# A change to a kernel

A Trainium2 kernel in Tile. Each change is traced through the code before it is run; then its result is given, and at the end why.

## The reference

~~~python
import math
import jax, jax.numpy as jnp
from jax import lax
import numpy as np
D_MODEL = 2048
BATCH = 1
SEQ = 256
DEPTH = 2
N_MIXERS = 2
N_HEADS = 8
HEAD_DIM_QK = 128
HEAD_DIM_V = 256
Q_BLOCK = 128
D_RNN = D_MODEL
N_RNN_BLOCKS = 8
RNN_BLOCK = D_RNN // N_RNN_BLOCKS
CONV_WIDTH = 4
RG_C = 8.0
D_FF = 4 * D_MODEL
D_PLE = 256
N_ATTN = (DEPTH + 1) // 2
N_REC = DEPTH // 2
EPS = 1e-6
kernel_name = 'hybrid_diffattn_rglru_sqrelu_ple'
def rmsnorm(x, g):
    xf = x.astype(jnp.float32)
    y = xf * lax.rsqrt(jnp.mean(xf * xf, axis=-1, keepdims=True) + EPS)
    return (y * g.astype(jnp.float32)).astype(x.dtype)
def lambda_init(layer_idx):
    return 0.8 - 0.6 * math.exp(-0.3 * layer_idx)
def diff_attention(xn, w_qkv, g_q, g_k, lam_q1, lam_k1, lam_q2, lam_k2, g_sub, w_o, lam0):
    B, S, _ = xn.shape
    nq = N_HEADS * 2 * HEAD_DIM_QK
    qkv = xn @ w_qkv
    q, k, v = jnp.split(qkv, [nq, 2 * nq], axis=-1)
    q = rmsnorm(q.reshape(B, S, N_HEADS, 2, HEAD_DIM_QK), g_q)
    k = rmsnorm(k.reshape(B, S, N_HEADS, 2, HEAD_DIM_QK), g_k)
    v = v.reshape(B, S, N_HEADS, HEAD_DIM_V)
    lam = (jnp.exp(jnp.sum(lam_q1.astype(jnp.float32) * lam_k1.astype(jnp.float32)))
           - jnp.exp(jnp.sum(lam_q2.astype(jnp.float32) * lam_k2.astype(jnp.float32)))
           + lam0)
    slopes = jnp.exp2(-8.0 * jnp.arange(1, N_HEADS + 1, dtype=jnp.float32) / N_HEADS)
    scale = HEAD_DIM_QK ** -0.5
    n_blk = S // Q_BLOCK
    qb = q.reshape(B, n_blk, Q_BLOCK, N_HEADS, 2, HEAD_DIM_QK).transpose(1, 0, 2, 3, 4, 5)
    k_pos = jnp.arange(S)
    def block(args):
        q_blk, start = args
        s = jnp.einsum('bqhcd,bkhcd->bhcqk', q_blk, k,
                       preferred_element_type=jnp.float32) * scale
        q_pos = start + jnp.arange(Q_BLOCK)
        dist = (q_pos[:, None] - k_pos[None, :]).astype(jnp.float32)
        s = s - slopes[None, :, None, None, None] * dist
        s = jnp.where(dist >= 0, s, -jnp.inf)
        pr = jax.nn.softmax(s, axis=-1)
        attn = pr[:, :, 0] - lam * pr[:, :, 1]
        return jnp.einsum('bhqk,bkhd->bqhd', attn, v,
                          preferred_element_type=jnp.float32)
    o = lax.map(block, (qb, jnp.arange(n_blk) * Q_BLOCK))
    o = o.transpose(1, 0, 2, 3, 4).reshape(B, S, N_HEADS, HEAD_DIM_V)
    o = rmsnorm(o, g_sub) * (1.0 - lam0)
    return o.reshape(B, S, N_HEADS * HEAD_DIM_V).astype(xn.dtype) @ w_o
def rglru_block(xn, w_in, conv_w, conv_b, w_ga, b_ga, w_gx, b_gx, lam, w_o):
    B, S, _ = xn.shape
    u = xn @ w_in
    gate, xr = jnp.split(u, 2, axis=-1)
    y = jax.nn.gelu(gate, approximate=True)
    xc = lax.conv_general_dilated(
        xr, conv_w[:, None, :].astype(xr.dtype), window_strides=(1,),
        padding=[(CONV_WIDTH - 1, 0)], dimension_numbers=('NWC', 'WIO', 'NWC'),
        feature_group_count=D_RNN) + conv_b
    xb = xc.reshape(B, S, N_RNN_BLOCKS, RNN_BLOCK)
    r = jax.nn.sigmoid((jnp.einsum('bsni,nij->bsnj', xb, w_ga).reshape(B, S, D_RNN)
                        + b_ga).astype(jnp.float32))
    ig = jax.nn.sigmoid((jnp.einsum('bsni,nij->bsnj', xb, w_gx).reshape(B, S, D_RNN)
                         + b_gx).astype(jnp.float32))
    log_a = -RG_C * r * jax.nn.softplus(-lam.astype(jnp.float32))
    a = jnp.exp(log_a)
    b = jnp.sqrt(-jnp.expm1(2.0 * log_a)) * (ig * xc.astype(jnp.float32))
    def combine(left, right):
        a1, b1 = left
        a2, b2 = right
        return a1 * a2, a2 * b1 + b2
    _, h = lax.associative_scan(combine, (a, b), axis=1)
    return (h.astype(xn.dtype) * y) @ w_o
def sqrelu_mlp(xn, w_up, w_down):
    return jnp.square(jax.nn.relu(xn @ w_up)) @ w_down
def setup_inputs(seed: int = 0) -> dict:
    key = jax.random.key(seed)
    ks = jax.random.split(key, 32)
    f32 = jnp.float32
    D, H, DK, DV = D_MODEL, N_HEADS, HEAD_DIM_QK, HEAD_DIM_V
    def nrm(k, shape, scale):
        return jax.random.normal(k, shape, f32) * scale
    def gain(k, shape):
        return 1.0 + 0.05 * jax.random.normal(k, shape, f32)
    a_c = jax.random.uniform(ks[20], (N_REC, D_RNN), f32, 0.9, 0.999)
    s = a_c ** (1.0 / RG_C)
    lam_rec = jnp.log(s) - jnp.log1p(-s)
    return {
        'x': jax.random.normal(ks[0], (BATCH, SEQ, D), f32),
        'p': jax.random.normal(ks[1], (DEPTH, BATCH, SEQ, D_PLE), f32),
        'g_mix': gain(ks[2], (DEPTH, D)),
        'g_mlp': gain(ks[3], (DEPTH, D)),
        'g_ple': gain(ks[4], (DEPTH, D)),
        'w_qkv': nrm(ks[5], (N_ATTN, D, 4 * H * DK + H * DV), D ** -0.5),
        'g_q': gain(ks[6], (N_ATTN, DK)),
        'g_k': gain(ks[7], (N_ATTN, DK)),
        'lam_q1': nrm(ks[8], (N_ATTN, DK), 0.1),
        'lam_k1': nrm(ks[9], (N_ATTN, DK), 0.1),
        'lam_q2': nrm(ks[10], (N_ATTN, DK), 0.1),
        'lam_k2': nrm(ks[11], (N_ATTN, DK), 0.1),
        'g_sub': gain(ks[12], (N_ATTN, DV)),
        'w_o_attn': nrm(ks[13], (N_ATTN, H * DV, D), (H * DV) ** -0.5),
        'w_in_rec': nrm(ks[14], (N_REC, D, 2 * D_RNN), D ** -0.5),
        'conv_w': nrm(ks[15], (N_REC, CONV_WIDTH, D_RNN), CONV_WIDTH ** -0.5),
        'conv_b': nrm(ks[16], (N_REC, D_RNN), 0.01),
        'w_gate_a': nrm(ks[17], (N_REC, N_RNN_BLOCKS, RNN_BLOCK, RNN_BLOCK), RNN_BLOCK ** -0.5),
        'b_gate_a': nrm(ks[18], (N_REC, D_RNN), 0.01),
        'w_gate_x': nrm(ks[19], (N_REC, N_RNN_BLOCKS, RNN_BLOCK, RNN_BLOCK), RNN_BLOCK ** -0.5),
        'b_gate_x': nrm(ks[21], (N_REC, D_RNN), 0.01),
        'lam_rec': lam_rec,
        'w_o_rec': nrm(ks[22], (N_REC, D_RNN, D), D_RNN ** -0.5),
        'w_up': nrm(ks[23], (DEPTH, D, D_FF), D ** -0.5),
        'w_down': nrm(ks[24], (DEPTH, D_FF, D), D_FF ** -0.5),
        'w_ple_proj': nrm(ks[25], (DEPTH, D_PLE, D), D_PLE ** -0.5),
        'w_ple_gate': nrm(ks[26], (DEPTH, D, D), D ** -0.5),
    }
def reference(x, p, g_mix, g_mlp, g_ple, w_qkv, g_q, g_k, lam_q1, lam_k1, lam_q2,
              lam_k2, g_sub, w_o_attn, w_in_rec, conv_w, conv_b, w_gate_a, b_gate_a,
              w_gate_x, b_gate_x, lam_rec, w_o_rec, w_up, w_down, w_ple_proj,
              w_ple_gate):
    h = x
    for i in range(DEPTH):
        xn = rmsnorm(h, g_mix[i])
        j = i // N_MIXERS
        if i % N_MIXERS == 0:
            mix = diff_attention(xn, w_qkv[j], g_q[j], g_k[j], lam_q1[j], lam_k1[j],
                                 lam_q2[j], lam_k2[j], g_sub[j], w_o_attn[j],
                                 lambda_init(i))
        else:
            mix = rglru_block(xn, w_in_rec[j], conv_w[j], conv_b[j], w_gate_a[j],
                              b_gate_a[j], w_gate_x[j], b_gate_x[j], lam_rec[j],
                              w_o_rec[j])
        h = h + mix
        h = h + sqrelu_mlp(rmsnorm(h, g_mlp[i]), w_up[i], w_down[i])
        ple_gate = jax.nn.sigmoid(rmsnorm(h, g_ple[i]) @ w_ple_gate[i])
        h = h + ple_gate * (p[i] @ w_ple_proj[i])
    return h
_drawn_inputs = setup_inputs
def setup_inputs(seed=0):
    import zlib
    import numpy as np
    out = dict(_drawn_inputs(seed))
    spreads = {}
    factors = {'g_ple': 7.817, 'conv_b': 4.552, 'b_gate_a': 64.0, 'b_gate_x': 30.094}
    for name, (base, spread) in spreads.items():
        noise = np.random.default_rng([zlib.crc32(name.encode()), seed]).standard_normal(out[name].shape)
        drawn = base * np.exp(spread * noise) if base else spread * noise
        out[name] = __import__('jax').numpy.asarray(drawn.astype(out[name].dtype))
    for name, factor in factors.items():
        out[name] = (out[name] * factor).astype(out[name].dtype)
    return out
~~~

## The kernel

This version passes the check below.

~~~python
import math
from contextlib import ExitStack
import concourse.bass as bass
import concourse.tile as tile
from concourse import mybir
from concourse.masks import make_identity
from concourse._compat import with_exitstack
F32 = mybir.dt.float32
F32R = mybir.dt.float32r
AF = mybir.ActivationFunctionType
ALU = mybir.AluOpType
AX = mybir.AxisListType
ENG = mybir.EngineType
PSUM = bass.MemoryType.PSUM
P = 128
D = 2048
SEQ = 256
NT = SEQ // P
NH = 8
DK = 128
DV = 256
DFF = 4 * D
DPLE = 256
NB = 512
EPS = 1e-6
KT_D = D // P
KC = 4
SK = 2
W_RAW = 3
W_SPLIT = 4
GW_AT = 3
GELU_C = math.sqrt(2.0 / math.pi)
NEG = -3.0e38
def lambda_init(i):
    return 0.8 - 0.6 * math.exp(-0.3 * i)
class Chunk:
    def __init__(self, src, nk):
        self.nk, self.raw, self.pre = nk, None, None
        self.pieces = [(lambda raw: raw[:, :nk], src)]
class Sub:
    own = None
    def __init__(self, chunk, k0):
        self.chunk, self.k0, self.hi, self.lo = chunk, k0, None, None
class Group:
    def __init__(self, w, k0, nk, n0, lhs, evict, flip=False):
        self.lhs, self.evict, self.nk, self.flip, self.subs, self.pre = lhs, evict, nk, flip, [], {}
        for c in range(0, nk, KC):
            n = min(KC, nk - c)
            r0 = (k0 + c) * P
            src = w[r0 : r0 + n * P, n0 : n0 + NB].rearrange("(c p) n -> p c n", p=P)
            ch = Chunk(src, n)
            self.subs += [Sub(ch, s) for s in range(0, n, SK)]
@with_exitstack
def trunk_kernel(ctx: ExitStack, tc, a, out):
    nc = tc.nc
    cp = ctx.enter_context(tc.tile_pool(name="cp", bufs=1))
    wraw = ctx.enter_context(tc.tile_pool(name="wraw", bufs=W_RAW))
    wsp = ctx.enter_context(tc.tile_pool(name="wsp", bufs=W_SPLIT))
    xp = ctx.enter_context(tc.tile_pool(name="xp", bufs=2))
    wk = ctx.enter_context(tc.tile_pool(name="wk", bufs=2))
    def t4(shape, dtype=F32):
        return wk.tile(shape, dtype, tag="t4", name="t4", bufs=3)
    def v4(shape, dtype=F32):
        return wk.tile(shape, dtype, tag="v4", name="v4", bufs=2)
    def t2(shape, dtype=F32):
        return wk.tile(shape, dtype, tag="t2", name="t2", bufs=3)
    def t1(shape, dtype=F32):
        return wk.tile(shape, dtype, tag="t1", name="t1", bufs=3)
    def big(shape, dtype=F32):
        return wk.tile(shape, dtype, tag="big", name="big", bufs=4)
    sm = ctx.enter_context(tc.tile_pool(name="sm", bufs=4))
    ps_acc = ctx.enter_context(tc.tile_pool(name="ps_acc", bufs=6, space=PSUM))
    ps_tp = ctx.enter_context(tc.tile_pool(name="ps_tp", bufs=2, space=PSUM))
    def psum(shape):
        return ps_acc.tile(shape, F32, tag="acc", name="acc")
    x = a["x"][0]
    p = a["p"]
    o_v = out[0].rearrange("(t p) d -> p t d", p=P)
    state = {"tick": 0}
    pending = []
    def defer(delay, fn):
        pending.append((state["tick"] + delay, len(pending), fn))
    def run_due(everything=False):
        while True:
            due = [e for e in pending if everything or e[0] <= state["tick"]]
            if not due:
                return
            for e in due:
                pending.remove(e)
                e[2]()
    h = cp.tile([P, NT, D], F32, name="h")
    x_v = x.rearrange("(t p) d -> p t d", p=P)
    def load_x(c0, n):
        nc.sync.dma_start(h[:, :, c0 : c0 + n], x_v[:, :, c0 : c0 + n])
    ident = cp.tile([P, P], F32, name="ident")
    make_identity(nc, ident)
    mhalf = cp.tile([P, 8], F32, name="mhalf")
    nc.gpsimd.memset(mhalf, -0.5)
    rows_g = t1([P, P])
    rows_a = t1([P, P])
    rows_b = t1([P, P])
    def vec_rows(v):
        return v.rearrange("l (c q) -> (l c) q", q=P)
    def load_rows(rows, names, queue=nc.gpsimd):
        at = 0
        for nm in names:
            v = vec_rows(a[nm]) if nm != "conv_w" else vec_rows(a[nm][0])
            queue.dma_start(rows[at : at + v.shape[0]], v)
            at += v.shape[0]
        return at
    def columns(rows, cols):
        n = cols.shape[1]
        tp = ps_tp.tile([P, NB], F32, name="tp")
        nc.tensor.transpose(tp[:, :n], rows[:n], ident[:n, :n])
        nc.vector.tensor_copy(cols, tp[:, :n])
    G_MIX, G_MLP, G_PLE = 0, 32, 64
    ng, na, nv = 32, 68, 128
    cols_g = cp.tile([P, ng], F32, name="cols_g")
    cols_a = cp.tile([P, na], F32, name="cols_a")
    cols_b = cp.tile([P, nv], F32, name="cols_b")
    load_rows(rows_g, ("g_mix",), nc.scalar)
    warm = sm.tile([P, 8], F32, name="warm", bufs=1)
    def gain(i):
        return cols_g[:, i : i + 1] if i < ng else cols_a[:, i - ng : i - ng + 1]
    g_sub = cols_a[:, 66:68]
    conv_w = cols_b[:, 0:64]
    conv_b = cols_b[:, 64:80]
    b_ga = cols_b[:, 80:96]
    b_gx = cols_b[:, 96:112]
    lam_r = cols_b[:, 112:128]
    LAM0 = lambda_init(0)
    gqs = cp.tile([P, 1], F32, name="gqs")
    gks = cols_a[:, 65:66]
    gss = cp.tile([P, 2], F32, name="gss")
    neg_lam = cp.tile([P, 1], F32, name="neg_lam")
    mtab = cp.tile([P, NT, SEQ], F32, name="mtab")
    def const_loads():
        load_rows(rows_a, ("g_mlp", "g_ple", "g_q", "g_k", "g_sub"))
        load_rows(rows_b, ("conv_w", "conv_b", "b_gate_a", "b_gate_x", "lam_rec"))
    def const_columns():
        columns(rows_a, cols_a)
        columns(rows_b, cols_b)
        nc.vector.tensor_scalar_mul(gqs, cols_a[:, 64:65], DK**-0.5)
        nc.vector.tensor_scalar_mul(gss, g_sub, 1.0 - LAM0)
    def lam_setup():
        lamv = t2([P, 4, DK])
        for i, nm in enumerate(("lam_q1", "lam_k1", "lam_q2", "lam_k2")):
            nc.gpsimd.dma_start(lamv[:, i], a[nm][0].partition_broadcast(P))
        def finish():
            lamm = t1([P, 2, DK])
            nc.vector.tensor_tensor(lamm, lamv[:, 0::2], lamv[:, 1::2], op=ALU.mult)
            lams = sm.tile([P, 2], F32, name="lams", bufs=1)
            nc.vector.tensor_reduce(lams, lamm, axis=AX.X, op=ALU.add)
            lame = sm.tile([P, 2], F32, name="lame", bufs=1)
            nc.scalar.activation(lame, lams, AF.Exp)
            nc.vector.tensor_tensor(neg_lam, lame[:, 1:2], lame[:, 0:1], op=ALU.subtract)
            nc.vector.tensor_scalar(neg_lam, neg_lam, LAM0, None, op0=ALU.subtract)
        defer(4, finish)
    def mask_setup():
        nc.gpsimd.iota(
            mtab, pattern=[[-P, NT], [1, SEQ]], base=0, channel_multiplier=-1, allow_small_or_imprecise_dtypes=True
        )
        nc.gpsimd.affine_select(
            mtab, mtab, pattern=[[P, NT], [-1, SEQ]], compare_op=ALU.is_ge, fill=NEG, base=0, channel_multiplier=1
        )
    sp8 = cp.tile([P, 16], F32, name="sp8")
    nsp8 = cp.tile([P, 16], F32, name="nsp8")
    def softplus_setup():
        def t(nm):
            return sm.tile([P, 16], F32, name=nm, bufs=1)
        neg, ab, u, s, s2, acc, ser = (t("sf" + c) for c in "nausqce")
        nc.vector.tensor_scalar_mul(neg, lam_r, -1.0)
        nc.vector.tensor_tensor(ab, lam_r, neg, op=ALU.max)
        nc.scalar.activation(u, ab, AF.Exp, scale=-1.0)
        nc.vector.tensor_scalar_add(s, u, 2.0)
        nc.vector.reciprocal(s, s)
        nc.vector.tensor_tensor(s, s, u, op=ALU.mult)
        nc.vector.tensor_tensor(s2, s, s, op=ALU.mult)
        nc.vector.tensor_scalar(acc, s2, 1.0 / 19, 1.0 / 17, op0=ALU.mult, op1=ALU.add)
        for d in (15, 13, 11, 9, 7, 5, 3, 1):
            nc.vector.tensor_tensor(acc, acc, s2, op=ALU.mult)
            nc.vector.tensor_scalar_add(acc, acc, 1.0 / d)
        nc.vector.scalar_tensor_tensor(ser, in0=acc, scalar=2.0, in1=s, op0=ALU.mult, op1=ALU.mult)
        nc.vector.scalar_tensor_tensor(ser, in0=neg, scalar=0.0, in1=ser, op0=ALU.max, op1=ALU.add)
        nc.vector.tensor_scalar_mul(sp8, ser, 8.0)
        nc.vector.tensor_scalar_mul(nsp8, ser, -8.0)
    def mm3(ps, lh, ll, rh, rl, start, stop):
        nc.tensor.matmul(ps, lhsT=lh, rhs=rh, start=start, stop=False)
        nc.tensor.matmul(ps, lhsT=lh, rhs=rl, start=False, stop=False)
        nc.tensor.matmul(ps, lhsT=ll, rhs=rh, start=False, stop=stop)
    def split(hi, lo, src):
        nc.scalar.copy(hi, src)
        nc.vector.tensor_tensor(lo, src, hi.bitcast(F32), op=ALU.subtract)
    def split_scaled(hi, lo, src, scale):
        nc.scalar.activation(hi, src, AF.Copy, scale=scale)
        nc.vector.scalar_tensor_tensor(lo, in0=src, scalar=scale, in1=hi.bitcast(F32), op0=ALU.mult, op1=ALU.subtract)
    def rstd(ss, n, width, name):
        m = sm.tile([P, n], F32, name=name + "_m")
        nc.gpsimd.tensor_scalar(m, ss, 1.0 / width, EPS, op0=ALU.mult, op1=ALU.add)
        r = sm.tile([P, n], F32, name=name + "_r")
        nc.gpsimd.tensor_tensor(r, m, mhalf[:, :n], op=ALU.pow)
        return r
    def x32(shape):
        return xp.tile(shape, F32R, tag="x32", name="x32")
    class Operand:
        def __init__(self, hi, lo):
            self.hi, self.lo = hi, lo
        def lhs(self, kt, t):
            return self.hi[:, kt, t * P : (t + 1) * P], self.lo[:, kt, t * P : (t + 1) * P]
    class Wide(Operand):
        def __init__(self):
            self.both = x32([P, KT_D, 2, SEQ])
            self.hi, self.lo = self.both[:, :, 0], self.both[:, :, 1]
    class Norm(Wide):
        def __init__(self, gcol):
            super().__init__()
            self.g = gcol
            self.ss = sm.tile([P, NT, D // NB], F32, name="n_ss", bufs=2)
            self.r = self.r2 = None
        def stat(self, nb):
            for t in range(NT):
                junk = t2([P, NB])
                nc.scalar.activation(
                    junk, h[:, t, nb * NB : (nb + 1) * NB], AF.Square, accum_out=self.ss[:, t, nb : nb + 1]
                )
            if nb == D // NB - 1:
                tot = sm.tile([P, NT], F32, name="n_tot", bufs=2)
                nc.vector.tensor_reduce(tot, self.ss, axis=AX.X, op=ALU.add)
                self.r = rstd(tot, NT, D, "n")
                self.r2 = sm.tile([P, NT], F32, name="n_r2", bufs=2)
                nc.gpsimd.tensor_tensor(self.r2, self.r, self.r, op=ALU.mult)
        def transpose(self, nb, b):
            tp = ps_tp.tile([P, 2, SEQ], F32, name="tp")
            k0 = nb * 4 + b * 2
            for i in range(2):
                for t in range(NT):
                    nc.tensor.transpose(
                        tp[:, i, t * P : (t + 1) * P], h[:, t, (k0 + i) * P : (k0 + i + 1) * P], ident
                    )
            for i in range(2):
                split_scaled(self.hi[:, k0 + i], self.lo[:, k0 + i], tp[:, i], gain(self.g + k0 + i))
        def rt(self, t):
            return self.r[:, t : t + 1]
        def feed(self, nb):
            self.stat(nb)
            for b in range(2):
                defer(1 + b, lambda b=b: self.transpose(nb, b))
    def stream(groups):
        subs = [s for g in groups for s in g.subs]
        chunks = []
        for s in subs:
            if not chunks or chunks[-1] is not s.chunk:
                chunks.append(s.chunk)
        cidx = {id(c): i for i, c in enumerate(chunks)}
        done = {"load": 0, "split": 0}
        def load_to(i):
            while done["load"] < min(i + 1, len(chunks)):
                c = chunks[done["load"]]
                c.raw = wraw.tile([P, KC, NB], F32, name="w_raw")
                if c.pre is not None:
                    c.pre()
                for dst, src in c.pieces:
                    if callable(src):
                        src()
                    else:
                        nc.sync.dma_start(dst(c.raw), src)
                done["load"] += 1
        def split_to(i):
            while done["split"] < min(i + 1, len(subs)):
                s = subs[done["split"]]
                load_to(cidx[id(s.chunk)])
                if s.own is not None:
                    s.own(s)
                else:
                    s.hi = wsp.tile([P, SK, NB], F32R, name="w_hi")
                    s.lo = wsp.tile([P, SK, NB], F32R, name="w_lo")
                    split(s.hi, s.lo, s.chunk.raw[:, s.k0 : s.k0 + SK])
                done["split"] += 1
        j = 0
        for g in groups:
            acc = [psum([P, NB]) for _ in range(4 if g.flip else NT)]
            kt = 0
            for i, s in enumerate(g.subs):
                load_to(cidx[id(s.chunk)] + W_RAW - 1)
                if i in g.pre:
                    g.pre[i](split_to)
                split_to(j + W_SPLIT - 1)
                j += 1
                if s.own is not None:
                    continue
                if g.flip:
                    x = g.lhs()
                    for f in range(4):
                        fs = slice(f * P, (f + 1) * P)
                        for kk in range(SK):
                            k = kt + kk
                            parts = [
                                (acc[f][:, :SEQ], s.lo[:, kk, fs], x.hi[:, k]),
                                (acc[f], s.hi[:, kk, fs], x.both[:, k].rearrange("p a t -> p (a t)")),
                            ]
                            if k == 0:
                                parts.reverse()
                            for n, (o, lh, rh) in enumerate(parts):
                                nc.tensor.matmul(
                                    o, lhsT=lh, rhs=rh, start=k == 0 and n == 0, stop=k == g.nk - 1 and n == 1
                                )
                else:
                    for t in range(NT):
                        for kk in range(SK):
                            k = kt + kk
                            lh, ll = g.lhs(k, t)
                            mm3(acc[t], lh, ll, s.hi[:, kk], s.lo[:, kk], k == 0, k == g.nk - 1)
                kt += SK
                state["tick"] += 1
                run_due()
            g.evict(acc)
        run_due(everything=True)
    groups = []
    pT = {}
    def p_setup(l):
        p_sb = t2([P, NT, DPLE])
        nc.gpsimd.dma_start(p_sb, p[l, 0].rearrange("(t q) d -> q t d", q=P))
        pT[l] = Operand(*(wk.tile([P, 2, SEQ], F32R, name="pT" + c, bufs=1) for c in "hl"))
        def transpose():
            tp = ps_tp.tile([P, 2, SEQ], F32, name="tp")
            for k in range(2):
                for t in range(NT):
                    nc.tensor.transpose(tp[:, k, t * P : (t + 1) * P], p_sb[:, t, k * P : (k + 1) * P], ident)
            split(pT[l].hi, pT[l].lo, tp)
        defer(4, transpose)
    n0 = Norm(G_MIX)
    attnT = [[big([P, 4, 3, P], F32R) for _ in range(2)] for _ in range(2)]
    qk = {}
    def qk_evict(which, hp):
        def evict(acc):
            qn = t4([P, NT, NB])
            for t in range(NT):
                nc.scalar.activation(qn[:, t], acc[t], AF.Copy, scale=n0.rt(t))
            ss = sm.tile([P, NT * 4], F32, name="q_ss")
            for t in range(NT):
                sq = t2([P, 4, DK])
                nc.scalar.activation(sq, acc[t], AF.Square, scale=n0.rt(t))
                nc.vector.tensor_reduce(ss[:, t * 4 : t * 4 + 4], sq, axis=AX.X, op=ALU.add)
            r = rstd(ss, NT * 4, DK, "q")
            def normalize():
                q8 = qn.rearrange("p t (g d) -> p (t g) d", d=DK)
                nc.vector.tensor_tensor(q8, q8, r.unsqueeze(2).broadcast_to([P, NT * 4, DK]), op=ALU.mult)
            defer(1, normalize)
            w = 0 if which == "q" else 2
            def transpose(b):
                if "t" not in qk:
                    qk["t"] = x32([P, 2, 4, 4, SEQ])
                hl = qk["t"][:, hp % 2, :, 2 * b : 2 * b + 2]
                tp = ps_tp.tile([P, 2, SEQ], F32, name="tp")
                for i in range(2):
                    g = 2 * b + i
                    for t in range(NT):
                        nc.tensor.transpose(tp[:, i, t * P : (t + 1) * P], qn[:, t, g * DK : (g + 1) * DK], ident)
                split_scaled(hl[:, w], hl[:, w + 1], tp, gqs if which == "q" else gks)
            for b in range(2):
                defer(3 + b, lambda b=b: transpose(b))
            if which == "k":
                defer(5, lambda: scores(hp))
        return evict
    def softmax(ps, heads, t, nk):
        n = len(heads)
        s = t2([P, n, 2, nk])
        for i, hd in enumerate(heads):
            nc.vector.scalar_tensor_tensor(
                s[:, i],
                in0=mtab[:, t, :nk].unsqueeze(1).broadcast_to([P, 2, nk]),
                scalar=2.0 ** -(hd + 1),
                in1=ps[:, i],
                op0=ALU.mult,
                op1=ALU.add,
            )
        s2 = s.rearrange("p n c k -> p (n c) k")
        nm = sm.tile([P, 2 * n], F32, name="nm")
        nc.vector.tensor_reduce(nm, s2, axis=AX.X, op=ALU.max)
        nc.vector.tensor_scalar_mul(nm, nm, -1.0)
        z = sm.tile([P, n, 2], F32, name="z")
        zf = z.rearrange("p n c -> p (n c)")
        for i in range(2 * n):
            nc.scalar.activation(s2[:, i], s2[:, i], AF.Exp, bias=nm[:, i : i + 1], accum_out=zf[:, i : i + 1])
        nc.vector.reciprocal(zf, zf)
        nc.vector.tensor_scalar_mul(z[:, :, 1], z[:, :, 1], neg_lam)
        at = t1([P, n, nk])
        for i in range(n):
            nc.vector.tensor_scalar_mul(s[:, i, 1], s[:, i, 1], z[:, i, 1:2])
            nc.vector.scalar_tensor_tensor(
                at[:, i], in0=s[:, i, 0], scalar=z[:, i, 0:1], in1=s[:, i, 1], op0=ALU.mult, op1=ALU.add
            )
        return at
    def scores(hp):
        qkv = qk["t"][:, hp % 2]
        q, k = Operand(qkv[:, 0], qkv[:, 1]), Operand(qkv[:, 2], qkv[:, 3])
        heads = (2 * hp, 2 * hp + 1)
        at0, at1 = [], [None, None]
        def dot(ps, g, t, nk):
            ts = slice(t * P, (t + 1) * P)
            mm3(ps, q.hi[:, g, ts], q.lo[:, g, ts], k.hi[:, g, :nk], k.lo[:, g, :nk], True, True)
        def late(i):
            ps = psum([P, 1, 2, SEQ])
            for c in range(2):
                dot(ps[:, 0, c], 2 * i + c, 1, SEQ)
            at1[i] = softmax(ps, heads[i : i + 1], 1, SEQ)
        def early():
            ps = psum([P, 2, 2, P])
            for i in range(2):
                for c in range(2):
                    dot(ps[:, i, c], 2 * i + c, 0, P)
            at0.append(softmax(ps, heads, 0, P))
        def transpose(i):
            tp = ps_tp.tile([P, 4, P], F32, name="tp")
            nc.tensor.transpose(tp[:, 0], at0[0][:, i], ident)
            nc.tensor.transpose(tp[:, 1], at1[i][:, 0, :P], ident)
            nc.tensor.transpose(tp[:, 2], at1[i][:, 0, P:], ident)
            hd = heads[i]
            split(attnT[hd // 4][0][:, hd % 4], attnT[hd // 4][1][:, hd % 4], tp[:, :3])
        early()
        defer(1, lambda: late(0))
        defer(2, lambda: late(1))
        defer(4, lambda: transpose(0))
        defer(5, lambda: transpose(1))
    def v_evict(hp):
        def evict(acc):
            vh = v4([P, NT, NB], F32R)
            vl = v4([P, NT, NB], F32R)
            for t in range(NT):
                split_scaled(vh[:, t], vl[:, t], acc[t], n0.rt(t))
            on = t4([P, NT, 2, DV])
            def pv(t):
                ps = psum([P, 2, DV])
                for i in range(2):
                    hd = 2 * hp + i
                    blocks = [(0, 0)] if t == 0 else [(1, 0), (2, 1)]
                    for n, (b, kt) in enumerate(blocks):
                        vs = slice(i * DV, (i + 1) * DV)
                        ah, al = (at[:, hd % 4, b] for at in attnT[hd // 4])
                        mm3(ps[:, i], ah, al, vh[:, kt, vs], vl[:, kt, vs], n == 0, n == len(blocks) - 1)
                ss = sm.tile([P, 2], F32, name="o_ss")
                for i in range(2):
                    junk = t2([P, NB])
                    nc.scalar.activation(junk[:, :DV], ps[:, i], AF.Square, accum_out=ss[:, i : i + 1])
                r = rstd(ss, 2, DV, "o")
                def scale():
                    for i in range(2):
                        nc.vector.tensor_scalar_mul(on[:, t, i], ps[:, i], r[:, i : i + 1])
                defer(1, scale)
            def transpose(i):
                tp = ps_tp.tile([P, 2, SEQ], F32, name="tp")
                for hf in range(2):
                    for t in range(NT):
                        nc.tensor.transpose(
                            tp[:, hf, t * P : (t + 1) * P], on[:, t, i, hf * P : (hf + 1) * P], ident
                        )
                for hf in range(2):
                    kt = hp * 4 + 2 * i + hf
                    split_scaled(oT().hi[:, kt], oT().lo[:, kt], tp[:, hf], gss[:, hf : hf + 1])
            for t in range(NT):
                defer(1 + t, lambda t=t: pv(t))
            for i in range(2):
                defer(4 + i, lambda i=i: transpose(i))
        return evict
    def add_to_h(acc, nb, scale):
        for t in range(NT):
            hb = h[:, t, nb * NB : (nb + 1) * NB]
            if scale is None:
                nc.vector.tensor_tensor(hb, hb, acc[t], op=ALU.add)
            else:
                nc.vector.scalar_tensor_tensor(
                    hb, in0=acc[t], scalar=scale()[:, t : t + 1], in1=hb, op0=ALU.mult, op1=ALU.add
                )
    def residual_evict(nb, norm, scale=None):
        def evict(acc):
            add_to_h(acc, nb, scale)
            if norm is not None:
                norm().feed(nb)
        return evict
    def later(make):
        box = []
        def get():
            if not box:
                box.append(make())
            return box[0]
        return get
    w_qkv = a["w_qkv"][0]
    for hp in range(4):
        groups.append(Group(w_qkv, 0, KT_D, hp * NB, n0.lhs, qk_evict("q", hp)))
        groups.append(Group(w_qkv, 0, KT_D, D + hp * NB, n0.lhs, qk_evict("k", hp)))
    for hp in range(4):
        groups.append(Group(w_qkv, 0, KT_D, 2 * D + hp * NB, n0.lhs, v_evict(hp)))
    oT = later(Wide)
    n_mlp0 = later(lambda: Norm(G_MLP))
    for nb in range(4):
        groups.append(Group(a["w_o_attn"][0], 0, KT_D, nb * NB, lambda kt, t: oT().lhs(kt, t), residual_evict(nb, n_mlp0)))
    FC = 1024
    NFC = DFF // FC
    FKT = FC // P
    def mlp(l, norm_in, norm_out):
        hid = {}
        def up_evict(c, half):
            def evict(acc):
                if half == 0:
                    hid[c] = Operand(big([P, FKT, SEQ], F32R), big([P, FKT, SEQ], F32R))
                for b in range(2):
                    u = t2([P, 2, SEQ])
                    for i in range(2):
                        ps = acc[2 * b + i]
                        other = t1([P, SEQ])
                        nc.scalar.copy(other, ps[:, SEQ:])
                        nc.vector.tensor_tensor(u[:, i], ps[:, :SEQ], other, op=ALU.add)
                    nc.vector.scalar_tensor_tensor(u, in0=u, scalar=0.0, in1=u, op0=ALU.max, op1=ALU.mult)
                    ks = slice(half * 4 + 2 * b, half * 4 + 2 * b + 2)
                    split(hid[c].hi[:, ks], hid[c].lo[:, ks], u)
            return evict
        def up(c):
            for half in range(2):
                groups.append(
                    Group(a["w_up"][l], 0, KT_D, c * FC + half * NB, norm_in, up_evict(c, half), flip=True)
                )
        def down(c):
            for nb in range(4):
                groups.append(
                    Group(
                        a["w_down"][l], c * FKT, FKT, nb * NB, lambda kt, t, c=c: hid[c].lhs(kt, t),
                        residual_evict(nb, norm_out if c == NFC - 1 else None, lambda: norm_in().r2),
                    )
                )
        up(0)
        for c in range(1, NFC):
            up(c)
            down(c - 1)
        down(NFC - 1)
    def ple(l, norm_in, norm_out):
        pps, sgs = {}, {}
        def pp_evict(nb):
            def evict(acc):
                pps[nb] = v4([P, NT, NB])
                for t in range(NT):
                    nc.scalar.copy(pps[nb][:, t], acc[t])
            return evict
        def gate(acc, nb, t):
            nc.scalar.activation(sgs[nb][:, t], acc[t], AF.Sigmoid, scale=norm_in().rt(t))
        def gate_evict(nb):
            def evict(acc):
                sgs[nb] = t4([P, NT, NB])
                for t in range(NT):
                    gate(acc, nb, t)
                if nb in pps:
                    add(pps[nb], nb)
                if nb == 3 and l == 0:
                    defer(8, lambda: p_setup(1))
            return evict
        def add(pp, nb):
            for t in range(NT):
                hb = h[:, t, nb * NB : (nb + 1) * NB]
                sg = sgs[nb][:, t]
                nc.vector.tensor_tensor(sg, sg, pp[t] if isinstance(pp, list) else pp[:, t], op=ALU.mult)
                nc.vector.tensor_tensor(hb, hb, sg, op=ALU.add)
                if norm_out is None:
                    nc.sync.dma_start(o_v[:, t, nb * NB : (nb + 1) * NB], hb)
            if norm_out is not None:
                norm_out().feed(nb)
        for nb in range(4):
            g = Group(a["w_ple_gate"][l], 0, KT_D, nb * NB, lambda kt, t: norm_in().lhs(kt, t), gate_evict(nb))
            last = norm_out is None and nb == 3
            pp = Group(
                a["w_ple_proj"][l], 0, 2, nb * NB, lambda kt, t: pT[l].lhs(kt, t),
                (lambda acc: add(acc, 3)) if last else pp_evict(nb),
            )
            groups.extend([g, pp] if last else [pp, g])
    n_ple0 = later(lambda: Norm(G_PLE))
    mlp(0, n_mlp0, n_ple0)
    n_mix1 = later(lambda: Norm(G_MIX + 16))
    ple(0, n_ple0, n_mix1)
    w_in = a["w_in_rec"][0]
    rg = {}
    yT = later(Wide)
    def rg_tiles():
        if not rg:
            rg["h"] = [big([P, 8, SEQ]) for _ in range(2)]
            rg["r"], rg["th"] = big([P, 8, SEQ]), big([P, 8, SEQ])
        return rg
    def gate_weights():
        w = yT().both[:, 8:16]
        return w[:, :, 0], w[:, :, 1]
    def xr_evict(nb):
        half = nb // 2
        def evict(acc):
            rg_tiles()
            xr = t4([P, NT, NB])
            for t in range(NT):
                nc.scalar.activation(xr[:, t], acc[t], AF.Copy, scale=n_mix1().rt(t))
            xt = t4([P, 4, SEQ + 3])
            nc.gpsimd.memset(xt[:, :, 0:3], 0.0)
            xc = t4([P, 4, SEQ])
            xch = v4([P, 4, SEQ], F32R)
            xcl = v4([P, 4, SEQ], F32R)
            def conv(b):
                cs = slice(2 * b, 2 * b + 2)
                tp = ps_tp.tile([P, 2, SEQ], F32, name="tp")
                for i in range(2):
                    for t in range(NT):
                        c0 = (2 * b + i) * P
                        nc.tensor.transpose(tp[:, i, t * P : (t + 1) * P], xr[:, t, c0 : c0 + P], ident)
                nc.scalar.copy(xt[:, cs, 3:], tp)
                for i in range(2):
                    c = 2 * b + i
                    ct = nb * 4 + c
                    nc.scalar.activation(
                        xc[:, c], tp[:, i], AF.Identity, scale=conv_w[:, 48 + ct : 49 + ct], bias=conv_b[:, ct : ct + 1]
                    )
                    for j in range(3):
                        nc.vector.scalar_tensor_tensor(
                            xc[:, c], in0=xt[:, c, j : j + SEQ], scalar=conv_w[:, j * 16 + ct : j * 16 + ct + 1],
                            in1=xc[:, c], op0=ALU.mult, op1=ALU.add,
                        )
                split(xch[:, cs], xcl[:, cs], xc[:, cs])
            def gates(c):
                gh, gl = gate_weights()
                n, jt = c // 2, c % 2
                ct = nb * 4 + c
                cc = ct % 8
                ps = psum([P, 2, SEQ])
                js = slice(jt * P, (jt + 1) * P)
                for g in range(2):
                    for k in range(2):
                        e = n * 4 + g * 2 + k
                        mm3(ps[:, g], gh[:, e, js], gl[:, e, js], xch[:, 2 * n + k], xcl[:, 2 * n + k], k == 0, k == 1)
                r, th, hx = rg["r"][:, cc], rg["th"][:, cc], rg["h"][half][:, cc]
                nc.scalar.activation(r, ps[:, 0], AF.Sigmoid, bias=b_ga[:, ct : ct + 1])
                ig = t1([P, SEQ])
                nc.scalar.activation(ig, ps[:, 1], AF.Sigmoid, bias=b_gx[:, ct : ct + 1])
                nc.scalar.activation(th, r, AF.Tanh, scale=sp8[:, ct : ct + 1])
                nc.vector.tensor_tensor(hx, ig, xc[:, c], op=ALU.mult)
            for b in range(2):
                defer(1 + b, lambda b=b: conv(b))
            for c in range(4):
                defer(5 - nb % 2 + c, lambda c=c: gates(c))
            if nb % 2 == 1:
                for n, fn in enumerate(recur(half)):
                    defer(8 + n, fn)
        return evict
    def recur(half):
        def decay(q):
            for c in range(4 * q, 4 * q + 4):
                ct = half * 8 + c
                nc.scalar.activation(rg["r"][:, c], rg["r"][:, c], AF.Exp, scale=nsp8[:, ct : ct + 1])
        def square(q):
            qs = slice(2 * q, 2 * q + 2)
            r, th = rg["r"][:, qs], rg["th"][:, qs]
            a2 = t2([P, 2, SEQ])
            nc.scalar.activation(a2, r, AF.Square)
            nc.vector.scalar_tensor_tensor(th, in0=a2, scalar=1.0, in1=th, op0=ALU.add, op1=ALU.mult)
        def root(q):
            qs = slice(4 * q, 4 * q + 4)
            th = rg["th"][:, qs]
            nc.scalar.activation(th, th, AF.Sqrt)
            nc.vector.tensor_tensor(th, th, rg["h"][half][:, qs], op=ALU.mult)
        def scan(q):
            for c in range(4 * q, 4 * q + 4):
                nc.vector.tensor_tensor_scan(
                    out=rg["h"][half][:, c], data0=rg["r"][:, c], data1=rg["th"][:, c], initial=0.0,
                    op0=ALU.mult, op1=ALU.add,
                )
        return [
            lambda: decay(0),
            lambda: decay(1),
            lambda: [square(q) for q in range(4)],
            lambda: [root(q) for q in range(2)],
            lambda: [scan(q) for q in range(2)],
        ]
    def gelu_evict(nb):
        def evict(acc):
            y = t4([P, NT, NB])
            for t in range(NT):
                rt = n_mix1().rt(t)
                g = t2([P, NB])
                nc.scalar.activation(g, acc[t], AF.Copy, scale=rt)
                z = t2([P, NB])
                nc.scalar.activation(z, acc[t], AF.Square, scale=rt)
                nc.scalar.activation(z, z, AF.Copy, scale=0.044715, bias=1.0)
                nc.vector.tensor_tensor(z, z, g, op=ALU.mult)
                nc.scalar.activation(z, z, AF.Tanh, scale=GELU_C)
                nc.vector.scalar_tensor_tensor(y[:, t], in0=z, scalar=1.0, in1=g, op0=ALU.add, op1=ALU.mult)
            def transpose(b):
                tp = ps_tp.tile([P, 2, SEQ], F32, name="tp")
                for i in range(2):
                    for t in range(NT):
                        c0 = (2 * b + i) * P
                        nc.tensor.transpose(tp[:, i, t * P : (t + 1) * P], y[:, t, c0 : c0 + P], ident)
                ks = slice(nb * 4 + 2 * b, nb * 4 + 2 * b + 2)
                hk = rg["h"][nb // 2][:, (nb % 2) * 4 + 2 * b : (nb % 2) * 4 + 2 * b + 2]
                hy = t2([P, 2, SEQ])
                nc.vector.scalar_tensor_tensor(hy, in0=tp, scalar=0.5, in1=hk, op0=ALU.mult, op1=ALU.mult)
                split(yT().hi[:, ks], yT().lo[:, ks], hy)
            for b in range(2):
                defer(2 + b, lambda b=b: transpose(b))
        return evict
    def gate_chunk(nb):
        ch = Chunk(None, KC)
        v = lambda raw: raw.rearrange("p k n -> p (k n)").rearrange("p (n g k j) -> p n g k j", n=2, g=2, k=2)
        ch.pieces = [
            (
                lambda raw, n=n, g=g: v(raw)[:, n, g],
                a[nm][0, 2 * nb + n].rearrange("(k q) j -> q k j", q=P),
            )
            for g, nm in enumerate(("w_gate_a", "w_gate_x"))
            for n in range(2)
        ]
        subs = [Sub(ch, k) for k in range(0, KC, SK)]
        def own(s):
            es = slice(2 * s.k0, 2 * s.k0 + 4)
            gh, gl = gate_weights()
            split(gh[:, es], gl[:, es], s.chunk.raw[:, s.k0 : s.k0 + SK].rearrange("p k (e j) -> p (k e) j", e=2))
        for s in subs:
            s.own = own
        return subs
    rec = [Group(w_in, 0, KT_D, D + nb * NB, lambda kt, t: n_mix1().lhs(kt, t), xr_evict(nb)) for nb in range(4)]
    rec += [Group(w_in, 0, KT_D, nb * NB, lambda kt, t: n_mix1().lhs(kt, t), gelu_evict(nb)) for nb in range(4)]
    for nb in range(4):
        g = rec[nb + 1]
        s0, s1 = gate_chunk(nb)
        g.subs = g.subs[:GW_AT] + [s0] + g.subs[GW_AT : GW_AT + 2] + [s1] + g.subs[GW_AT + 2 :]
    groups.extend(rec)
    n_mlp1 = later(lambda: Norm(G_MLP + 16))
    for nb in range(4):
        groups.append(Group(a["w_o_rec"][0], 0, KT_D, nb * NB, lambda kt, t: yT().lhs(kt, t), residual_evict(nb, n_mlp1)))
    n_ple1 = later(lambda: Norm(G_PLE + 16))
    mlp(1, n_mlp1, n_ple1)
    ple(1, n_ple1, None)
    first = groups[0]
    chunks = [first.subs[i].chunk for i in range(0, len(first.subs), KC // SK)]
    w0 = w_qkv[: KC * P, :NB].rearrange("(c p) n -> p c n", p=P)
    chunks[0].pieces = []
    for k in range(0, KC, SK):
        chunks[0].pieces += [
            (None, lambda k=k: load_x(k * P, SK * P)),
            (lambda raw, k=k: raw[:, k : k + SK], w0[:, k : k + SK]),
        ]
    for i in range(1, 4):
        chunks[i].pre = lambda i=i: load_x(i * NB, NB)
    def feed_x(i):
        n0.transpose(i // 2, i % 2)
        if i % 2 == 1:
            n0.stat(i // 2)
    first.pre = {i: (lambda _, i=i: feed_x(i + 1)) for i in range(7)}
    def begin(split_to):
        with tc.manual_schedule(engines={ENG.DVE, ENG.Activation, ENG.PE}):
            nc.scalar.activation(warm, mhalf, AF.Copy)
            columns(rows_g, cols_g)
            for i in range(2):
                feed_x(i)
                split_to(i)
    first.pre[0] = begin
    defer(1, const_loads)
    defer(3, mask_setup)
    defer(5, const_columns)
    defer(9, lam_setup)
    defer(12, softplus_setup)
    defer(40, lambda: p_setup(0))
    stream(groups)
_INS = [
    "x", "p", "g_mix", "g_mlp", "g_ple", "w_qkv", "g_q", "g_k", "lam_q1", "lam_k1", "lam_q2", "lam_k2", "g_sub",
    "w_o_attn", "w_in_rec", "conv_w", "conv_b", "w_gate_a", "b_gate_a", "w_gate_x", "b_gate_x", "lam_rec", "w_o_rec",
    "w_up", "w_down", "w_ple_proj", "w_ple_gate",
]
_OUTS = [((1, SEQ, D), "float32")]
def kernel(**inputs):
    import numpy as _np
    import concourse.bacc as _bacc
    import concourse.tile as _tile
    from concourse import mybir as _mybir
    from concourse.bass_utils import run_bass_kernel_spmd as _run
    nc = _bacc.Bacc("TRN2", target_bir_lowering=False, num_devices=1)
    arrays, args = {}, {}
    for name in _INS:
        v = _np.ascontiguousarray(inputs[name])
        arrays[f"in_{name}_dram"] = v
        args[name] = nc.dram_tensor(f"in_{name}_dram", v.shape, _mybir.dt.from_np(v.dtype), kind="ExternalInput").ap()
    shape, dtype = _OUTS[0]
    out = nc.dram_tensor("out_0_dram", shape, _mybir.dt.from_np(_np.dtype(dtype)), kind="ExternalOutput").ap()
    with _tile.TileContext(nc) as tc:
        trunk_kernel(tc, args, out)
    r = _run(nc, [arrays], core_ids=[0])
    return r.results[0]["out_0_dram"]
~~~

## The check

Each version is built for the chip and then run in the instruction-level simulator with its race detector on. The run must end, and the outputs must be finite and agree with the reference within bounds. A version can fail by a data race, a semaphore race, a deadlock, NaN or inf, wrong values, a read of memory that it has not written, or a refusal by the build. The simulator fills memory that was never written with NaN and refuses most reads of bytes that still belong to an earlier tile. Tile gives a tile its slot at its first write; tiles of one tag take their slots in the order in which the code first writes them, while other ready work may be reordered; a deadlock over slots is found when the kernel is built. The race detector takes semaphore waits and drains, with what follows from them, as order. Queue order serves between TensorE's matmuls and transposes, except in the row-tile case below; on another engine it does not order a compute instruction's write after an earlier compute instruction's read, whatever the distance. It also counts as data races, when nothing orders them, two engines on one PSUM bank and 32-partition quadrant, reads included; two matmuls from different row tiles of one tiling mode into one bank and quadrant; and two Pool instructions in which different Q7 cores both read or both write the same 16 partitions, the cores being counted from each operand's start partition. A wait on an engine's compute instruction covers its earlier compute instructions. Most reads of SBUF or PSUM bytes last written under another tensor's name are refused, padding included.

## Change 1, to the kernel above

~~~diff
--- before.py
+++ after.py
@@ -28,7 +28,7 @@
 SK = 2
 W_RAW = 3
 W_SPLIT = 4
-GW_AT = 3
+GW_AT = 2
 GELU_C = math.sqrt(2.0 / math.pi)
 NEG = -3.0e38
 def lambda_init(i):
@@ -637,10 +637,10 @@
             for b in range(2):
                 defer(1 + b, lambda b=b: conv(b))
             for c in range(4):
-                defer(5 - nb % 2 + c, lambda c=c: gates(c))
+                defer(4 + c, lambda c=c: gates(c))
             if nb % 2 == 1:
                 for n, fn in enumerate(recur(half)):
-                    defer(8 + n, fn)
+                    defer(9 + n, fn)
         return evict
     def recur(half):
         def decay(q):
@@ -667,9 +667,11 @@
         return [
             lambda: decay(0),
             lambda: decay(1),
-            lambda: [square(q) for q in range(4)],
-            lambda: [root(q) for q in range(2)],
-            lambda: [scan(q) for q in range(2)],
+            lambda: [square(0), square(1)],
+            lambda: [square(2), square(3)],
+            lambda: root(0),
+            lambda: [root(1), scan(0)],
+            lambda: scan(1),
         ]
     def gelu_evict(nb):
         def evict(acc):
@@ -696,7 +698,7 @@
                 nc.vector.scalar_tensor_tensor(hy, in0=tp, scalar=0.5, in1=hk, op0=ALU.mult, op1=ALU.mult)
                 split(yT().hi[:, ks], yT().lo[:, ks], hy)
             for b in range(2):
-                defer(2 + b, lambda b=b: transpose(b))
+                defer((2 if nb % 2 else 6) + b, lambda b=b: transpose(b))
         return evict
     def gate_chunk(nb):
         ch = Chunk(None, KC)
@@ -719,8 +721,9 @@
         return subs
     rec = [Group(w_in, 0, KT_D, D + nb * NB, lambda kt, t: n_mix1().lhs(kt, t), xr_evict(nb)) for nb in range(4)]
     rec += [Group(w_in, 0, KT_D, nb * NB, lambda kt, t: n_mix1().lhs(kt, t), gelu_evict(nb)) for nb in range(4)]
-    for nb in range(4):
-        g = rec[nb + 1]
+    rec = [rec[i] for i in (0, 1, 4, 2, 5, 3, 6, 7)]
+    for nb, at in enumerate((1, 2, 4, 6)):
+        g = rec[at]
         s0, s1 = gate_chunk(nb)
         g.subs = g.subs[:GW_AT] + [s0] + g.subs[GW_AT : GW_AT + 2] + [s1] + g.subs[GW_AT + 2 :]
     groups.extend(rec)
~~~

### Trace

1. Diff by hunk.
   - `GW_AT` 3 to 2: position of the gate-weight subs in `g.subs`.
   - `gates(c)` delay becomes `4 + c`, and `recur` delay becomes `9 + n`.
   - `recur` returns 7 functions, not 5. They touch `rg["r"]`, `rg["th"]`, `rg["h"][half]` and one `t2` per square.
   - `gelu_evict` transposes: delay 6, 7 for even nb and 2, 3 for odd nb. They touch `y` (t4), `yT` and `rg["h"]`.
   - `rec` reordered to xr0, xr1, gelu0, xr2, gelu1, xr3, gelu2, gelu3. Gate chunks sit in xr1, gelu0, gelu1, gelu2 (raw slots of `wraw`, `yT().both[:, 8:16]`).

2. Clock. Each group has 8 normal subs, so 8 ticks; an own sub hits `continue` and adds none. With the xr0 evict at tick 0, the evicts are xr1 8, gelu0 16, xr2 24, gelu1 32, xr3 40, gelu2 48, gelu3 56. Each evict follows the `run_due()` of its own tick.

3. Are gate weights written in time? `GW_AT=2` gives subs c0a, c0b, s0, c1a, c1b, s1, c2a, c2b, c3a, c3b (indices 0 to 9). `split_to(j + W_SPLIT - 1)` runs three ahead. So s0 (index 2) is split at the last sub of the preceding group, and s1 (index 5) at index 2. `gates(0)` is due at relative tick 4, which is the end of index 4. Both halves are emitted before it, for xr1 as for the later three.

4. Are they overwritten too early? The tight place is xr1 followed by gelu0. In xr1, normal indices 0,1,3,4,6,7,8,9 give ticks 1 to 8. `gates(3)` of nb 0 is due at tick 7 and runs at the end of index 8. The s0 of nb 1 is split at the start of index 9. The read is therefore emitted one sub before the overwrite, and Tile's tracked WAR holds the writer. Chunk nb 2 is first split near tick 23, after the nb 1 gates at 12 to 15. Chunk nb 3 is split near 39, after the nb 2 gates at 28 to 31. Margin is one sub, and it is enough.

5. Raw tiles. The chunk list dedupes only neighbours, so a gate group lists c0@0, G@1, c1@2, G@3, c2@4, c3@5, with `cidx[G]=3`. Does the double load break three slots?
   - At index -1: `split_to` of s0 does `load_to(3)`. Load @2 can take the slot of the preceding c3@-1, whose splits came by index -4. Load @3 can take c0@0, whose splits came at -3 and -2.
   - `c.raw` now names G@3, and s0 reads it. G@1 is written and never read.
   - At index 2: `load_to(5)`. Load @4 can take G@1, with no reader pending. Load @5 can take c1@2, whose splits came at indices 0 and 1. Then s1 reads G@3, still live.
   - At index 6: load @6 can take G@3, last read emitted at index 2. At index 8: load @7 can take c2@4, split by index 4.
   
   No load waits on a split emitted after it, so no slot cycle forms. In xr1 followed by gelu0 the pattern simply repeats.

6. First write of `yT`. It now comes at the last sub of xr0. The tag x32 has two buffers: `n_mix1` holds one and `n_ple0` the other. The last reads of `n_ple0` are the gate-projection matmuls ending at tick -8, already emitted. The slot is obtainable.

7. Shared `r` and `th` between halves. Half 0 gates run at 4 to 7 (cc 0 to 3) and 12 to 15 (cc 4 to 7). `recur(0)`, appended at tick 8, is due at 17,18,19,20,21,22,23: decay(0), decay(1), squares 0-1, squares 2-3, root(0), root(1) with scan(0), scan(1). Every square reads an already decayed `r`: channels 0..3 at 17 and 4..7 at 18. Each root follows its squares, and each scan its root. Half 1 gates overwrite cc 0 from tick 28, after scan(1) at 23. `recur(1)` runs 49 to 55, after the nb 3 gates at 44 to 47. The values keep the old formula.

8. Do the gelu transposes meet an unscanned `h`? gelu0 is due at 22 and 23 and reads `rg["h"][0]` channels 0:2 and 2:4. scan(0) is due at 22 as well, so order inside a tick matters. `due` follows list order; the scan entry was appended at tick 8 and the transpose at 16, so scan(0) is emitted first. gelu2: scan(0) is due at 54, appended at 40; the transpose is due at 54, appended at 48. Same order. gelu1 at 34, 35 reads channels 4..7 scanned at 23. gelu3 at 58, 59 reads those scanned at 55. The suspicion fails in all four.

9. `yT` data against gate weights. gelu0 and gelu1 write kt 0..7, disjoint from 8:16. gelu2 writes kt 8..11 at 54, 55, after the last nb 3 gate read at 47, and no gate split follows. gelu3 writes 12..15 at 58, 59. The first `w_o_rec` group reaches kt 12 in its seventh sub, after tick 62, so it reads finished operands.

10. Tag t4, three buffers. Each xr evict takes `xr`, `xt`, `xc`; the first two end at relative tick 2 and `xc` at 7. `y0` is written at 16, when `xc1` had its last read at 15, and is read until 23; xr2 takes all three at 24. `y1` lives 32 to 35, `y2` 48 to 55, `y3` 56 to 59, and xr3 starts at 40. There is never a fourth live tile. Tag v4: `xch`, `xcl` live relative 1 to 7 only, two buffers, never overlapping.

11. Tag t2, three buffers. `p_sb` for layer 1 is written at tick 0 and read at 4, with no other t2 in between. The gelu evict uses `g`, `z` in succession, and squares and `hy` are consumed on the spot. Tag big: four `rg` tiles in four slots; `mlp(1)` takes them after tick 59. `h[1]` is first written at 28 and first read afterwards.

12. PSUM. A rec group holds two `acc` tiles, and its gates take one bank each, four more at ticks 4 to 7: six buffers, all evicted by readers emitted with them. Transposes use `ps_tp` with immediate readers. Tile orders same-bank accesses of two engines. No operand, dtype or engine is new in these instructions.

13. Weighing. No failure emerged. The riskiest new access is the s0 split of gate chunk 1 over weights still read by `gates(3)` of nb 0. It is closed by `defer(4 + c, ...)`, which places that gate at tick 7, one sub before the split. Second is scan(0) against the even transposes in the same tick, closed by append order in `run_due`. The forecast is that the version ends cleanly with right values.

Verdict before the run: it passes the check (chance of passing: 93 in 100).

### Result

The version passed the check.

## Why change 1 passed

A near version gave wrong values:

~~~text
output 0 (1, 256, 2048): relative error 2.209e-01 (under 2e-2 is asked for); farthest at (0, 81, 633): -1.8256175518035889 for 2.141824722290039
~~~

From that version to this one:

~~~diff
--- before.py
+++ after.py
@@ -699,5 +699,5 @@
                 split(yT().hi[:, ks], yT().lo[:, ks], hy)
             for b in range(2):
-                defer((6 if nb == 2 else 2) + b, lambda b=b: transpose(b))
+                defer((2 if nb % 2 else 6) + b, lambda b=b: transpose(b))
         return evict
     def gate_chunk(nb):
~~~

The order broke most easily at `gelu_evict(0)`, which now runs before `xr_evict(2)`. Taking the `xr_evict(0)` eviction as tick 0, `xr_evict(1)` runs at 8 and queues `recur(0)` with `defer(9 + n, fn)`, due at 17 to 23. `scan(0)` is due at 22 and writes channels 0 to 3 of `rg["h"][0]`. `gelu_evict(0)` runs at 16, and its transposes read those channels as `hk`. With `defer((2 if nb % 2 else 6) + b, ...)` they are due at 22 and 23. In tick 22, `run_due` follows the order of `pending`, so the scan entry of tick 8 runs ahead of the transpose entry of tick 16.

The near version had `(6 if nb == 2 else 2) + b`. Only nb 0 differs: 18 and 19, ahead of `scan(0)`. There `hk` still held `ig * xc` from `gates`. Tile tracks dependencies in the order in which the code issues them, so this early read was properly ordered against the later write. That fits the message: finite values, relative error 2.209e-01, no race. The message names no channel, but the runs differ in this line alone. The rule comes from the code: a deferred reader must be issued after its writer.

The trace in hindsight. The forecast was right, but steps 4 and 13 are false about which gate weights the early split overwrites. Step 8 decided it: it recounted 22 and 23 for `gelu_evict(0)` and settled the tie at 22 by append order; the near version's failure confirms that this place matters. Step 13 ranks that read second, behind the gate-weight overwrite, which it and step 4 misplace. In `own`, s0 has `s.k0` 0 and writes `es` 0 to 3, while `gates(3)` has `n` 1 and reads `e` 4 to 7. The last reader of what s0 of nb 1 overwrites is `gates(1)` of nb 0, issued at tick 5, the end of index 6; the split comes at the start of index 9. The weights of `gates(3)`, issued at tick 7, are overwritten by s1 only at index 2 of the next group, after tick 10. The margin is wider than one sub, and the place holds. The pass settles for the checker the doubts over the twice-loaded gate chunk, the three `t4` slots and the early first write of `yT`. It does not settle them for the chip. No step rested on left-out lines.

To carry over. When deferred work or groups are reordered, compute the due tick of each reader and of the in-place writer it needs, and break ties by the order of the `defer` calls. A reader issued ahead of the in-place writer it needs can give finite wrong values, with no race reported.
